# A change to a kernel

A Trainium2 kernel in raw Bass. Each change is traced through the code before it is run; then its result is given, and at the end why.

## The inputs

From the reference program:

~~~python
D_MODEL = 1024
BATCH = 1
SEQ = 256
DEPTH = 1
MIX_WIDTH = D_MODEL
DIFF_WIDTH = MIX_WIDTH // 2
RET_WIDTH = MIX_WIDTH - DIFF_WIDTH
N_DIFF_HEADS = 4
DIFF_V_DIM = DIFF_WIDTH // N_DIFF_HEADS
DIFF_QK_DIM = DIFF_V_DIM // 2
N_RET_HEADS = 4
RET_V_DIM = RET_WIDTH // N_RET_HEADS
RET_QK_DIM = RET_V_DIM // 2
DIFF_QK_COLS = N_DIFF_HEADS * 2 * DIFF_QK_DIM
RET_QK_COLS = N_RET_HEADS * RET_QK_DIM
SPLIT_SIZES = (DIFF_QK_COLS, DIFF_QK_COLS, DIFF_WIDTH, RET_QK_COLS, RET_QK_COLS, RET_WIDTH, RET_WIDTH)
SPLIT_POINTS = (512, 1024, 1536, 1792, 2048, 2560)
IN_COLS = 3072
ROPE_THETA = 500000.0
ROPE_FRACTION = 4
RET_THETA = 10000.0
Q_BLOCK = 128
RET_CHUNK = 128
N_KEYS = 128
N_EXPERTS = N_KEYS * N_KEYS
PEER_HEADS = 8
PEER_TOPK = 16
PEER_KEY_DIM = 256
PEER_TOKEN_BLOCK = 128
EPS = 1e-6
CHUNK = 64
N_MEM = 256
SSD_HEADS = 16
SSD_HEAD_DIM = 64
SSD_D_INNER = SSD_HEADS * SSD_HEAD_DIM
SSD_GROUPS = 4
SSD_STATE = 128
SSD_CONV = 4
MLA_HEADS = 16
MLA_Q_RANK = 384
def setup_inputs(seed=0):
    out = dict(first_inputs(seed))
    for name, value in second_inputs(seed + 1).items():
        if name != "x":
            out[name + "_2"] = value
    return out
def setup_inputs(seed=0):
    import zlib
    import numpy as np
    out = dict(_drawn_inputs(seed))
    spreads = {}
    factors = {'diff_lambda': 4.316,
     'ret_norm_g': 2.926,
     'norm_mix_w_2': 2.935,
     'ssd_conv_b_2': 6.301,
     'ssd_norm_w_2': 4.717,
     'mla_q_norm_w_2': 8.0,
     'mla_kv_norm_w_2': 8.0,
     'norm_memx_w_2': 8.0,
     'norm_mem_w_2': 8.0,
     'norm_ffn_w_2': 4.746,
     'ffn_conv_b_2': 22.305,
     'norm_final_w_2': 7.933,
     'ssd_d_2': 4.82}
    for name, (base, spread) in spreads.items():
        noise = np.random.default_rng([zlib.crc32(name.encode()), seed]).standard_normal(out[name].shape)
        drawn = base * np.exp(spread * noise) if base else spread * noise
        out[name] = __import__('jax').numpy.asarray(drawn.astype(out[name].dtype))
    for name, factor in factors.items():
        out[name] = (out[name] * factor).astype(out[name].dtype)
    return out
~~~

## The kernel

This version passes the check below. Parts that the changes do not touch are left out, as marked.

~~~python
from contextlib import ExitStack
import numpy as np
import concourse.bass as bass
from concourse import mybir
ALU = mybir.AluOpType
ACT = mybir.ActivationFunctionType
F32 = mybir.dt.float32
F32R = mybir.dt.float32r
I32 = mybir.dt.int32
U32 = mybir.dt.uint32
AX = mybir.AxisListType.X
P = 128
T, D = 256, 1024
TT = T // P
# ... lines 15 to 20 stand in the diff
MH, MNOPE, MROPE, MV = 16, 64, 32, 64
MQ = MNOPE + MROPE
DTQ, KVR = 16 + 384, 256 + 32
FF = 2816 // P
NEG = -1.0e30
NR = 3
NS = 3
STAGES = [("w_in", 24), ("w_out", 8), ("queries", 20), ("mem_k", 8), ("mem_v", 8), ("experts", 2 * NK),
          ("z", 8), ("dt_q", 4), ("kv_rope", 4), ("xbc", 16), ("q_up", 5), ("kv_up", 4),
          ("w_out_2", 16), ("mem_q", 8), ("mem_o", 8), ("ffn", 3 * FF)]
SLOT, _n = {}, 0
for _name, _k in STAGES:
    SLOT[_name] = _n
# ... lines 34 to 46 left out
def _steps():
    at, source = {}, []
    def stage(name, slots):
        at[name] = len(source)
        source.extend(slots)
    x = SLOT["experts"]
# ... lines 53 to 57 left out
    order = ["w_in", "w_out", "mem_k", "queries", "mem_v", "experts", "dt_q", "kv_rope", "z", "q_up", "kv_up", "xbc",
             "w_out_2", "mem_q", "mem_o", "ffn"]
    for name in order:
        n = dict(STAGES)[name]
        if name == "experts":
            stage("early_down", down[:EARLY])
            stage("bridge", late[:1])
            stage("early_up", up[:EARLY])
            stage("late", late[1:])
        elif name == "mem_v":
# ... lines 68 to 76 stand in the diff
            stage(name, [SLOT[name] + (k + KD) % (2 * KD) for k in range(2 * KD)])
        elif name == "queries":
            x = SLOT[name]
            q = [x + QUERY_ORDER[i][1] * 5 + QUERY_ORDER[i][2] for i in range(20)]
            values = list(range(SLOT["mem_v"], SLOT["mem_v"] + 8))
            stage(name, q[:19])
            stage("mem_v_first", values[:2])
            stage("last_keys", q[19:])
            stage("mem_v", values[2:])
        else:
            stage(name, range(SLOT[name], SLOT[name] + n))
    return at, source
STEP, SOURCE = _steps()
# ... lines 90 to 99 left out
COPIES = [("w_in", 7, 5), ("mem_k", 8, 0), ("mem_v", 4, 0), ("dt_q", 1, 1), ("kv_rope", 1, 1), ("z", 4, 0),
# ... lines 101 to 129 left out
HALF_AT, AHEAD = (1, 2, 4, 5, 7, 8, 10, 12, 14), 3
HALVES = [(0, 0), (1, 0), (2, 0), (0, 1), (1, 1), (2, 1)] + [(k, t) for k in range(3, KD) for t in range(TT)]
USE = {"experts": 0, "w_out_2": 1, "mem_o": 2, "ffn": 3}
RAW_AT = [(4, 0), (5, 0), (6, 0), (7, 0), (0, 0), (1, 0), (2, 0), (3, 0)]
# ... lines 134 to 140 stand in the diff
def shape_constants():
    f = np.float32
    pos = np.arange(T, dtype=f)
# ... lines 144 to 181 left out
AREA = dict(
    x_scaled=(24576, 26624), squares=(26624, 27648),
    proj=(0, 6144), qk_t=(6144, 9216), decay=(9216, 11264), gate_r=(11264, 12288), e_diff=(12288, 13312),
# ... lines 185 to 198 left out
def two_blocks(nc, weights, consts, cols_in, rows_in, x_in, mem_in, pos_in, out):
    with ExitStack() as ctx:
# ... lines 201 to 208 left out
        h_t = sb("h_hi", [P, KD, T], F32R), sb("h_lo", [P, KD, T], F32R)
# ... lines 210 to 222 left out
        sm = sb("sm", [P, 2, 16])
        rope = sb("rope", [P, 130])
        pos_i = sb("pos_i", [P, TT], I32)
        bank = ctx.enter_context(nc.psum_tensor("bank", [P, 8, 512], F32))
# ... lines 227 to 253 left out
        qk_t = area("qk_t", "p (b t) -> p b t", t=T)
        decay = area("decay", "p (h j i) -> p h j i", h=HD, j=TT)
        gate_r = area("gate_r", "p (t c) -> p t c", t=TT)
        e_diff = area("e_diff", "p (b k) -> p b k", k=T)
# ... lines 258 to 260 left out
        p_ret = area("p_ret", "p (h j i) -> p h j i", h=HD, j=TT)
# ... lines 262 to 291 left out
        s = {name: ctx.enter_context(nc.semaphore(name)) for name in (
            "x_loaded", "x_rest_loaded", "ident_loaded", "cols_loaded", "rows_loaded", "pos_loaded", "later_loaded", "mem_loaded",
            "mixer_half", "mixer_added", "out_stored",
            "keys_copied", "mem_kv_stored", "mem_kv_loaded", "chosen_all", "mem_hi_made", "hi_made", "split", "spent", "phase", "split_act", "split_dve", "lo_made", "gain_loaded", "tri_loaded", "mask_loaded", "act_product", "act_hi_made", "dve_done", "act_done",
# ... lines 296 to 302 stand in the diff
            "gelu_done", "weighed", "spread_weighed", "early_weighed",
            "conv_done", "filter_step", "latents_scaled", "choice_made", "residual_half", "residual_added", "gain_row_loaded", "gain_turned", "mix_gain", "final1_scaled", "mix_scale", "memx_scale", "row_made", "row_copied",
            "xbc_scaled", "gained", "out_ready", "half_ready",
# ... lines 306 to 316 left out
        def wait_slot(pe, n):
            pe.wait_ge(s["split"], n + 1)
# ... lines 319 to 377 left out
        def _(pe):
            def product(out_, a, b, start, stop, **kw):
                pe.matmul(out_, a[0], b[0], start=start, stop=False, **kw)
                pe.matmul(out_, a[0], b[1], start=False, stop=False, **kw)
                return pe.matmul(out_, a[1], b[0], start=False, stop=stop, **kw)
            def both(pair, *index):
                return [x[index] for x in pair]
            def rounded_w(out_, w, b, start):
                pe.matmul(out_, w[0], b[0], start=start, stop=False, skip_group_check=True)
                return pe.matmul(out_, w[0], b[1], start=False, stop=False, skip_group_check=True)
            def rest_w(out_, w, b, stop):
                return pe.matmul(out_, w[1], b[0], start=False, stop=stop, skip_group_check=True)
            def rounded_x(out_, x, w, start):
                pe.matmul(out_, x[0], w[0], start=start, stop=False, skip_group_check=True)
                return pe.matmul(out_, x[1], w[0], start=False, stop=False, skip_group_check=True)
            def rest_x(out_, x, w, stop):
                return pe.matmul(out_, x[0], w[1], start=False, stop=stop, skip_group_check=True)
            def channels_slot(n, out_, src, ready=None):
                wait_rounded(pe, n)
                for k in range(KD):
                    if ready:
                        ready(k)
                    rounded_w(out_, both(w_parts, every, n % NS, slice(k * P, (k + 1) * P)), both(src, every, k, slice(0, T)),
                              start=(k == 0))
                wait_slot(pe, n)
                for k in range(KD):
                    mm = rest_w(out_, both(w_parts, every, n % NS, slice(k * P, (k + 1) * P)), both(src, every, k, slice(0, T)),
# ... lines 405 to 410 stand in the diff
                        rounded_x(bank[:, 2 * t + h, :], both(src, every, k, slice(t * P, (t + 1) * P)),
                                  both(w_parts, every, n % NS, slice(h * 512, (h + 1) * 512)), start=start)
                wait_slot(pe, n)
                for t in range(TT):
                    for h in range(2):
                        mm = rest_x(bank[:, 2 * t + h, :], both(src, every, k, slice(t * P, (t + 1) * P)),
                                    both(w_parts, every, n % NS, slice(h * 512, (h + 1) * 512)), stop=stop)
                        if stop and signal and 2 * t + h < 3:
                            mm.then_inc(s[signal], 1)
                mm.then_inc(s["spent"], 1)
            every = slice(0, P)
            w_parts = (w_hi, w_lo)
# ... lines 423 to 472 left out
            def in_unit(i):
                c, half = i // KD, i % 2
                k0, n = i % KD - half, STEP["w_in"] + i // 2
                x = lambda k, t: both(h_t, every, k, slice(t * P, (t + 1) * P))
                w = lambda k: both(w_parts, every, n % NS, slice((k - k0) * 512, (k - k0) * 512 + 512))
                b = lambda t: bank[:, 2 * (c % 2) + t, :]
                if half == 0:
                    if k0 == 0 and c >= 2:
                        pe.wait_ge(s["copied_act"], c - 1)
                        pe.wait_ge(s["copied_dve"], c - 1)
# ... lines 483 to 494 left out
            def diff_pair(p, to):
                pe.wait_ge(s["in_rotated"], (2, 2, 4, 4, 8, 8)[p])
# ... lines 497 to 508 left out
            mm.then_inc(s["gains_turned"], 1)
            for i in range(8, 20):
                in_unit(i)
            pe.wait_ge(s["gains_copied"], 1)
            diff_pair(0, 4)
            diff_pair(1, 5)
            for i in range(20, 24):
                in_unit(i)
            pe.wait_ge(s["decay_arg"], HD)
            diff_pair(2, 6)
# ... lines 519 to 535 stand in the diff
                    pe.wait_ge(s["diff_out_copied"], u)
                for k in range(2):
                    mm = pe.transpose(bank[:, 6, k * P:(k + 1) * P], a_diff[:, u % 2, k * P:(k + 1) * P], ident)
                mm.then_inc(s["diff_turned"], 1)
            def diff_out(u):
                h, t = units[u]
                pe.wait_ge(s["diff_t_copied"], u + 1)
                for k in range(2):
                    mm = pe.matmul(bank[:, 6, T:T + P], at_diff[:, u % 2, k, :],
                                   proj[:, k, 1024 + h * P:1024 + (h + 1) * P], start=(k == 0), stop=(k == 1))
                mm.then_inc(s["diff_out"], 1)
# ... lines 547 to 557 stand in the diff
                diff_out(u)
            def half_turn(name, source, bank0):
                for p in range(2):
                    for b in (2 * p, 2 * p + 1):
                        for t in range(TT):
# ... lines 563 to 576 stand in the diff
                    for j in range(TT):
                        mm = pe.matmul(bank[:, 6 + t, h * P:(h + 1) * P], p_ret[:, h, j, t * P:(t + 1) * P],
                                       proj[:, j, 2048 + h * P:2048 + (h + 1) * P], start=(j == 0), stop=(j == 1))
                mm.then_inc(s["ret_out"], 1)
# ... lines 581 to 583 left out
            pe.wait_ge(s["copied_act"], 5)
            pe.wait_ge(s["copied_dve"], 5)
            pe.wait_ge(s["norm_scaled"], SCALED["mem"])
            half_turn("mem_a", lambda b, t: mem[:, t, b * P:(b + 1) * P], 0)
            pe.wait_ge(s["turned_out_act"], TURN["qk"][1] + 3)
# ... lines 589 to 607 stand in the diff
                    pe.wait_ge(s["copied_act"], COPY["mem_k"][0] + j - 1)
                channels_slot(n, bank[:, 4 + j % 2, 0:T], mem_t)
            low("mem_b", 3)
            pe.wait_ge(s["head_mixed"], 1)
            half_turn("mix_d", lambda b, t: mix[:, t, b * P:(b + 1) * P], 0)
            mem_key(0)
            pe.wait_ge(s["copied_act"], 7)
# ... lines 615 to 626 stand in the diff
                    pe.wait_ge(s["norm_scaled"], SCALED["ffn"])
                    turn("ffn_norm", lambda b, t: x_scaled[:, t, b * P:(b + 1) * P], KD)
            def values(i):
                c, n = i // 4, VALUE_SLOT[i]
# ... lines 631 to 633 left out
                for half in range(2):
                    k = 2 * (i % 4) + half
                    for t in range(TT):
                        rounded_x(bank[:, 4 + 2 * c + t, :], both(mem_t, every, k, slice(t * P, (t + 1) * P)),
                                  both(w_parts, every, n % NS, slice(half * 512, (half + 1) * 512)), start=(k == 0))
                wait_slot(pe, n)
                for half in range(2):
                    k = 2 * (i % 4) + half
                    for t in range(TT):
                        mm = rest_x(bank[:, 4 + 2 * c + t, :], both(mem_t, every, k, slice(t * P, (t + 1) * P)),
                                    both(w_parts, every, n % NS, slice(half * 512, (half + 1) * 512)), stop=(k == KD - 1))
                mm.then_inc(s["spent"], 1)
            for i, (what, b, at) in enumerate(QUERY_ORDER):
# ... lines 647 to 650 left out
                if what == "query":
# ... lines 652 to 654 left out
                    channels_slot(n, bank[:, j % 3, 0:T], h_t, (lambda k: low("ffn_norm", max(k, 1))) if j == 0 else None)
                else:
                    pe.wait_ge(s["split_dve"], 4 * b + 4)
                    if b == 0:
                        pe.wait_ge(s["copied_act"], COPY["mem_k"][0] + 8)
# ... lines 660 to 662 left out
                    for t in range(TT):
                        for i in range(4):
                            mm = product(bank[:, 4 + 2 * (b % 2) + t, i * P:(i + 1) * P],
                                         both(pq_t, every, 4 * b + i, slice(t * P, (t + 1) * P)),
                                         both(w_parts, every, n % NS, slice(i * P, (i + 1) * P)), start=True, stop=True)
# ... lines 668 to 670 left out
            def early_down(k, c0, c1):
# ... lines 672 to 678 left out
                for c in range(c0, c1):
                    mm = product(bank[:, 4 + k % 3, 0:T], both(w_parts, every, n % NS, slice(c * P, (c + 1) * P)),
                                 both(h_t, every, c, slice(0, T)), start=(c == 0), stop=(c == KD - 1))
                if c1 == KD:
                    mm.then_inc(s["spent"], 1)
            for k in range(E_FIRST - 1):
                if k in (0, 2):
                    pe.wait_ge(s["copied_act"], COPY["mem_v"][0] + 2 + k)
# ... lines 687 to 713 left out
            def down(n, k, u, at=None):
                pe.wait_ge(s["split"], n + 1)
                for c in range(KD):
                    mm = product(bank[:, 4 + u if at is None else at, 0:T], both(w_parts, every, k, slice(c * P, (c + 1) * P)),
                                 both(h_t, every, c, slice(0, T)), start=(c == 0), stop=(c == KD - 1))
                mm.then_inc(s["spent"], 1)
            def up(n, k, u, done, start=False, stop=False):
                pe.wait_ge(s["split"], n + 1)
                pe.wait_ge(s["weighed"], done)
                for t in range(TT):
                    for h in range(2):
                        mm = product(bank[:, 2 * t + h, :], both(act_t, every, u, slice(t * P, (t + 1) * P)),
                                     both(w_parts, every, k, slice(h * 512, (h + 1) * 512)), start=start, stop=stop,
                                     skip_group_check=True)
# ... lines 728 to 734 left out
            X = STEP["late"] - 1
# ... lines 736 to 747 left out
            def up_unit(name, c, depth, k, src, first_block, width, bank0):
                p = c * depth + k
                n, half = STEP[name] + p // 2, p % 2
                x = lambda t: both(src, every, first_block + k, slice(t * P, (t + 1) * P))
                w = both(w_parts, every, n % NS, slice(half * 512, half * 512 + width))
# ... lines 753 to 761 left out
            def panel(name, c, width, bank0, ready=None):
                for i in range(KD // 2):
                    n = STEP[name] + c * (KD // 2) + i
                    x = lambda k, t: both(h_t, every, k, slice(t * P, (t + 1) * P))
                    w = lambda k: both(w_parts, every, n % NS, slice(k % 2 * 512, k % 2 * 512 + width))
# ... lines 767 to 782 left out
            pe.wait_ge(s["copied_act"], c0 + 1)
            pe.wait_ge(s["copied_dve"], d0 + 1)
# ... lines 785 to 789 left out
            def up(i):
                name, c, depth, k = UP[i]
                p = 3 * (name == "kv_up") + c
                if k == 0 and p >= 2:
                    pe.wait_ge(s["copied_act"], q0 + p - 1)
                    pe.wait_ge(s["copied_dve"], p0 + p - 1)
# ... lines 796 to 802 left out
            pe.wait_ge(s["copied_act"], z0 + 4)
# ... lines 804 to 841 left out
            def qk_turn(i, to):
                src = kcat if i % 2 else q
# ... lines 844 to 873 left out
            def out_turn(pair, to):
                pe.wait_ge(s["mla_out_copied"], pair + 1)
# ... lines 876 to 907 left out
            pe.wait_ge(s["copied_act"], COPY["kv_up"][0] + 4)
            pe.wait_ge(s["copied_dve"], COPY["kv_up"][1] + 4)
# ... lines 910 to 1005 left out
            def mem_q(j):
                n = STEP["mem_q"] + j
                if j >= 4 and j % 2 == 0:
                    pe.wait_ge(s["copied_act"], qa + (j - 4) // 2 + 1)
                elif j >= 4:
                    pe.wait_ge(s["copied_dve"], qd + (j - 4) // 2 + 1)
                channels_slot(n, bank[:, j % 4, 0:T], h_t, (lambda k: low("norm_memx", k)) if j == 0 else None)
            def mem_scores(u):
                h, t = xunits[u]
                pe.wait_ge(s["copied_act"], qa + h + 1)
                pe.wait_ge(s["copied_dve"], qd + h + 1)
# ... lines 1017 to 1038 left out
            def mem_o(k):
                n = STEP["mem_o"] + k
                if k == 0:
                    pe.wait_ge(s["copied_act"], qa + 4)
                    pe.wait_ge(s["copied_dve"], qd + 4)
# ... lines 1044 to 1094 left out
            def ffn_down(n, k, u, done, start=False, stop=False):
                pe.wait_ge(s["split"], n + 1)
                pe.wait_ge(s["ffn_act"], done)
                for t in range(TT):
                    for h in range(2):
                        mm = product(bank[:, 2 * t + h, :], both(act_t, every, u, slice(t * P, (t + 1) * P)),
                                     both(w_parts, every, k % NS, slice(h * 512, (h + 1) * 512)), start=start, stop=stop,
                                     skip_group_check=True)
# ... lines 1103 to 1120 left out
        def _(act):
            done = [0]
            def link(ins):
                done[0] += 1
                ins.then_inc(s["act_done"], 1)
                act.wait_ge(s["act_done"], done[0])
# ... lines 1127 to 1131 left out
            def hi_parts(upto):
                for n in range(made[0], upto):
                    width = DTQ if 0 <= n - STEP["dt_q"] < 4 else KVR if 0 <= n - STEP["kv_rope"] < 4 else 512
                    if width < 512:
                        k = n % NS
                        act.wait_ge(loaded[k], 16 * (n // NR + 1))
                        act.wait_ge(s["spent"], n - (NS - 1))
                        nc.scalar.copy(used(w_hi[:, k, :], width), used(ring[:, k, :], width)).then_inc(s["hi_made"], 1)
                    elif n < NS:
                        act.wait_ge(loaded[n], 16)
                        nc.scalar.copy(w_hi[:, n, :], ring[:, n, :]).then_inc(s["hi_made"], 1)
                    else:
                        hi_part(n, n % NS, 16 * (n // NR + 1))
                made[0] = max(made[0], upto)
# ... lines 1146 to 1165 left out
            def norm_sums(which, src):
                for t in range(TT):
                    nc.scalar.activation(squares, src[:, t, :], ACT.Square, accum_out=ssq[:, t:t + 1]).then_inc(s["norm_summed"], 1)
                    act.wait_ge(s["norm_summed"], 2 * which + t + 1)
            def norm(which, src):
                for t in range(TT):
                    nc.scalar.activation(squares, src[:, t, :], ACT.Square, accum_out=ssq[:, t:t + 1]).then_inc(s["norm_summed"], 1)
# ... lines 1173 to 1176 left out
                nc.scalar.mul(x_scaled[:, 0, :], src[:, 0, :], rstd[:, 2:3]).then_inc(s["norm_scaled"], 1)
            def by_tokens(name, depth, widths, dst):
                for c, w in enumerate(widths):
# ... lines 1180 to 1182 left out
                    nc.scalar.copy(dst[:, 0, c * 512:c * 512 + w], bank[:, 2 * (c % 2), 0:w]).then_inc(s["copied_act"], 1)
            def raw_hi(name, at, gain):
                for b in range(KD):
# ... lines 1186 to 1188 left out
                    nc.scalar.mul(h_t[0][:, b, :], bank[:, to, c:c + T], gain(b)).then_inc(s["split_act"], 1)
# ... lines 1190 to 1196 left out
            def by_channels(name, blocks, dst, bank0=0):
                for j in range(0, blocks, 2):
                    hi_parts(STEP[name] + j + 1 + NS)
                    act.wait_ge(s["spent"], STEP[name] + j + 1)
                    nc.scalar.copy(dst[:, j, :], bank[:, bank0 + j % 4, 0:T]).then_inc(s["copied_act"], 1)
# ... lines 1202 to 1206 left out
            for b in range(KD):
# ... lines 1208 to 1210 left out
                nc.scalar.mul(h_t[0][:, b, :], bank[:, to, c:c + T], col("attn_g", b)).then_inc(s["split_act"], 1)
# ... lines 1212 to 1232 left out
            def in_copied(c):
# ... lines 1234 to 1236 left out
                nc.scalar.mul(proj[:, 0, c * 512:(c + 1) * 512], bank[:, 2 * (c % 2), :], rstd[:, 2:3]).then_inc(s["copied_act"], 1)
            def diff_evac(p, at):
                act.wait_ge(s["turned"], TURN["qk"][0] + p + 1)
                nc.scalar.copy(qk_t[:, 2 * p:2 * p + 2, :], bank[:, at, :].rearrange("p (b t) -> p b t", t=T)).then_inc(s["turned_out_act"], 1)
# ... lines 1241 to 1252 left out
            hi_parts(12 + NS)
            in_copied(2)
            diff_evac(2, 6)
# ... lines 1256 to 1262 stand in the diff
            diff_exp(0)
            for u in range(8):
                if u + 1 < 8:
                    diff_exp(u + 1)
                hi_parts(13 + u + NS)
                act.wait_ge(s["diff_turned"], u + 1)
                if u >= 2:
                    act.wait_ge(s["diff_out"], u - 1)
                nc.scalar.copy(at_diff[:, u % 2, :, :], bank[:, 6, 0:T].rearrange("p (k q) -> p k q", k=2))\
                    .then_inc(s["diff_t_copied"], 1)
# ... lines 1273 to 1277 left out
            act.wait_ge(s["diff_out_copied"], 8)
            def diff_squares(t):
                for h in range(HD):
# ... lines 1281 to 1285 left out
            diff_squares(1).then_inc(s["head_squared"], 1)
# ... lines 1287 to 1291 left out
            act.wait_ge(s["head_factor"], 1)
            for t in range(TT):
                for h in range(HD):
                    ins = nc.scalar.mul(mix[:, t, h * P:(h + 1) * P], o_diff[:, t, h * P:(h + 1) * P], stat[:, 24 + 4 * t + h:25 + 4 * t + h])
            ins.then_inc(s["head_mixed"], 1)
            act.wait_ge(s["spent"], STEP["w_in"] + 24)
            for t in range(TT):
                nc.scalar.activation(gate_r[:, t, :], bank[:, 2 + t, :], ACT.Silu, scale=rstd[:, 2 + t:3 + t]).then_inc(s["copied_act"], 1)
            turned_hi("mix_d", h_t, 4, lambda b: stat[:, 96:97], bank0=0)
            hi_parts(25 + NS)
            act.wait_ge(s["ret_centered"], 1)
            for h in range(HD):
                ins = nc.scalar.activation(area("squares")[:, h * P:(h + 1) * P], o_ret[:, 0, h * P:(h + 1) * P], ACT.Square,
                                           accum_out=stat[:, 32 + h:33 + h])
            ins.then_inc(s["head_squared"], 1)
            def mem_k_copied(j):
                act.wait_ge(s["spent"], KEY_SLOT[j] + 1)
                nc.scalar.copy(mk_first[:, j, :], bank[:, 4 + j % 2, 0:T]).then_inc(s["copied_act"], 1)
            mem_k_copied(0)
# ... lines 1311 to 1313 left out
            hi_parts(27 + NS)
            act.wait_ge(s["head_factor"], 2)
            for h in range(HD):
# ... lines 1317 to 1337 stand in the diff
            hi_parts(KEY_SLOT[6] + 1 + NS)
            mem_k_copied(6)
            turned_hi("ffn_norm", h_t, 4, lambda b: col("ffn_g", 4 + b), first=4, skip=4)
            hi_parts(KEY_SLOT[7] + 1 + NS)
            mem_k_copied(7)
# ... lines 1343 to 1351 left out
            for c in range(2):
# ... lines 1353 to 1355 left out
                for t in range(TT):
                    nc.scalar.copy(mv_first[:, t, c * 512:(c + 1) * 512], bank[:, 4 + 2 * c + t, :])\
                        .then_inc(s["copied_act"], 1)
            act.wait_ge(s["copied_act"], COPY["mem_v"][0] + 4)
# ... lines 1360 to 1406 left out
            X = STEP["late"] - 1
# ... lines 1408 to 1452 left out
            nc.scalar.mul(lat[:, 0, 0:DTQ], bank[:, 4, 0:DTQ], late[:, 0:1]).then_inc(s["copied_act"], 1)
# ... lines 1454 to 1456 left out
            nc.scalar.mul(lat[:, 0, 512:512 + KVR], bank[:, 6, 0:KVR], late[:, 0:1]).then_inc(s["copied_act"], 1)
            act.wait_ge(s["copied_act"], COPY["kv_rope"][0] + 1)
            act.wait_ge(s["copied_dve"], COPY["kv_rope"][1] + 1)
# ... lines 1460 to 1475 left out
            for c in range(2):
# ... lines 1477 to 1479 left out
                for t in range(TT):
                    nc.scalar.activation(z[:, t, c * 512:(c + 1) * 512], bank[:, 2 * c + t, :], ACT.Silu, scale=late[:, t:t + 1]).then_inc(s["copied_act"], 1)
# ... lines 1482 to 1485 left out
            def up_copied(p):
# ... lines 1487 to 1494 left out
                if p < 3:
                    nc.scalar.copy(q[:, 0, c * 512:(c + 1) * 512], b).then_inc(s["copied_act"], 1)
                else:
                    b = b.rearrange("p (h c) -> p h c", c=128)
                    nc.scalar.copy(kc(0)[:, 4 * c:4 * c + 4, 0:64], b[:, :, 0:64])
                    nc.scalar.copy(vm(0)[:, 4 * c:4 * c + 4, :], b[:, :, 64:128]).then_inc(s["copied_act"], 1)
# ... lines 1501 to 1527 left out
            def out_hi(pair, at):
                act.wait_ge(s["o_turned"], pair + 1)
# ... lines 1530 to 1604 left out
            def q_copied(j):
                act.wait_ge(s["spent"], STEP["mem_q"] + j + 1)
                nc.scalar.copy(mq_t[:, j, :], bank[:, j % 4, 0:T]).then_inc(s["copied_act"], 1)
            def mem_exp(u):
                act.wait_ge(s["mem_shift"], u + 1)
                b = bank[:, 4 + u % 2, 0:T]
                nc.scalar.activation(b, b, ACT.Exp, bias=sm[:, u % 2, 0:1], scale=late[:, 2 + u % 2:3 + u % 2],
                                     accum_out=sm[:, u % 2, 1:2]).then_inc(s["mem_exp"], 1)
# ... lines 1613 to 1700 left out
        def _(dve):
            v = nc.vector
            done = [0]
            def link(ins):
                done[0] += 1
                ins.then_inc(s["dve_done"], 1)
                dve.wait_ge(s["dve_done"], done[0])
            def signal(name):
# ... lines 1709 to 1733 left out
            def norm(which, src):
# ... lines 1735 to 1739 left out
                v.tensor_scalar(x_scaled[:, 1, :], src[:, 1, :], rstd[:, 3:4], None, ALU.mult).then_inc(s["norm_scaled"], 1)
            def by_tokens(name, depth, widths, dst):
                for c, w in enumerate(widths):
                    p = (c + 1) * depth
                    dve.wait_ge(s["spent"], STEP[name] + (p + 1) // 2)
                    v.tensor_copy(dst[:, 1, c * 512:c * 512 + w], bank[:, 2 * (c % 2) + 1, 0:w]).then_inc(s["copied_dve"], 1)
            def raw_lo(name, at, gain):
                for b in range(KD):
# ... lines 1748 to 1750 left out
                    v.scalar_tensor_tensor(out=h_t[1][:, b, :], in0=bank[:, to, c:c + T], scalar=gain(b), in1=h_t[0][:, b, :].bitcast(F32),
# ... lines 1752 to 1772 left out
            def by_channels(name, blocks, dst, bank0=0):
                for j in range(1, blocks, 2):
                    dve.wait_ge(s["spent"], STEP[name] + j + 1)
                    v.tensor_copy(dst[:, j, :], bank[:, bank0 + j % 4, 0:T]).then_inc(s["copied_dve"], 1)
# ... lines 1777 to 1782 left out
            def rotate(x1, x2, cos, sin, tmp):
                v.tensor_tensor(tmp(0), x1, cos, ALU.mult)
                v.tensor_tensor(tmp(1), x2, sin, ALU.mult)
                v.tensor_tensor(tmp(2), x2, cos, ALU.mult)
                link(v.tensor_tensor(tmp(3), x1, sin, ALU.mult))
                v.tensor_tensor(x1, tmp(0), tmp(1), ALU.subtract)
                link(v.tensor_tensor(x2, tmp(2), tmp(3), ALU.add))
            dve.wait_ge(s["cols_loaded"], 16)
            for b in range(KD):
# ... lines 1792 to 1794 left out
                v.scalar_tensor_tensor(out=h_t[1][:, b, :], in0=bank[:, to, c:c + T], scalar=col("attn_g", b), in1=h_t[0][:, b, :].bitcast(F32),
# ... lines 1796 to 1808 left out
            v.tensor_reduce(lam[:, 0:2], lt, AX, ALU.add).then_inc(s["lambda_products"], 1)
# ... lines 1810 to 1827 left out
            def rotated(c, t, g0, g1, half, cos, sin):
# ... lines 1829 to 1839 left out
                v.tensor_tensor(x2, c_, d, ALU.add).then_inc(s["in_rotated"], 1)
                dve.wait_ge(s["in_rotated"], {0: 1, 1: 3, 3: 5}[c] + (t if c < 2 else 2 * t + g0 // 4))
            def in_copied(c):
# ... lines 1843 to 1845 left out
                v.tensor_scalar(proj[:, 1, c * 512:(c + 1) * 512], bank[:, 2 * (c % 2) + 1, :], rstd[:, 3:4], None, ALU.mult).then_inc(s["copied_dve"], 1)
            def both_copied(c):
                dve.wait_ge(s["copied_dve"], c + 1)
                dve.wait_ge(s["copied_act"], c + 1)
            def diff_evac(p, at):
                dve.wait_ge(s["turned"], TURN["qk"][0] + p + 1)
                v.tensor_copy(qk_t[:, 2 * p:2 * p + 2, :], bank[:, at, :].rearrange("p (b t) -> p b t", t=T)).then_inc(s["turned_out_dve"], 1)
# ... lines 1853 to 1859 left out
            dve.wait_ge(s["gains_turned"], 1)
            v.tensor_copy(stat[:, 96:101], bank[:, 5, 0:5]).then_inc(s["gains_copied"], 1)
# ... lines 1862 to 1864 left out
                rotated(1, t, 0, 8, 8, "cos_d", "sin_d")
            decay_arg(3)
            diff_evac(1, 5)
# ... lines 1868 to 1881 stand in the diff
                v.scalar_tensor_tensor(out=a_diff[:, u % 2, :], in0=b[:, 0:T], scalar=sm[:, u % 2, 6:7],
                                       in1=tmp, op0=ALU.mult, op1=ALU.add).then_inc(s["diff_mixed"], 1)
            def out_copied(u):
                h, t = u // 2, u % 2
                dve.wait_ge(s["diff_out"], u + 1)
                v.tensor_copy(o_diff[:, t, h * P:(h + 1) * P], bank[:, 6, T:T + P]).then_inc(s["diff_out_copied"], 1)
            diff_shift(0)
            diff_mixed(0)
            for u in range(8):
                if u:
                    out_copied(u - 1)
                if u + 1 < 8:
                    diff_shift(u + 1)
# ... lines 1895 to 1900 left out
                if u + 1 < 8:
                    diff_mixed(u + 1)
            out_copied(7)
            diff_evac(5, 5)
            def ret_decayed(h):
                dve.wait_ge(s["ret_scores"], h + 1)
                dve.wait_ge(s["decay_exp"], h + 1)
                v.scalar_tensor_tensor(out=p_ret[:, h, :, :].rearrange("p j i -> p (j i)"), in0=bank[:, 4 + h % 2, :],
                                       scalar=0.125, in1=decay[:, h, :, :].rearrange("p j i -> p (j i)"),
                                       op0=ALU.mult, op1=ALU.mult).then_inc(s["ret_decayed"], 1)
            def head_mean(i):
                c = 32 * i
                dve.wait_ge(s["head_squared"], i + 1)
                v.tensor_scalar(stat[:, c + 8:c + 16], stat[:, c:c + 8], 1.0 / P, EPS, ALU.mult, ALU.add).then_inc(s["head_mean"], 1)
            def head_factor(i):
# ... lines 1916 to 1921 left out
                ins.then_inc(s["head_factor"], 1)
                dve.wait_ge(s["head_factor"], i + 1)
            ret_decayed(0)
            ret_decayed(1)
            turned_lo("mem_a", mem_t, 4, lambda b: col("mem_g", b), bank0=0)
            head_mean(0)
            ret_decayed(2)
            ret_decayed(3)
            head_factor(0)
            turned_lo("mem_b", mem_t, 4, lambda b: col("mem_g", 4 + b), bank0=0, first=4)
            dve.wait_ge(s["ret_out"], HD)
            heads = lambda a: a.rearrange("p (h c) -> p h c", c=P)
            for t in range(TT):
                v.tensor_reduce(stat[:, 64 + 4 * t:68 + 4 * t], heads(bank[:, 6 + t, :]), AX, ALU.add)
            turned_lo("mix_d", h_t, 4, lambda b: stat[:, 96:97], bank0=0)
            signal("head_summed")
            dve.wait_ge(s["head_summed"], 1)
            link(v.tensor_scalar(stat[:, 72:80], stat[:, 64:72], 1.0 / P, None, ALU.mult))
            for t in range(TT):
                v.tensor_tensor(heads(o_ret[:, t, :]), heads(bank[:, 6 + t, :]),
                                stat[:, 72 + 4 * t:76 + 4 * t].unsqueeze(2).broadcast_to([P, HD, P]), ALU.subtract).then_inc(s["ret_centered"], 1)
            dve.wait_ge(s["ret_centered"], 2)
            sq = area("rot")[:, 0:512]
            link(v.tensor_tensor(sq, o_ret[:, 1, :], o_ret[:, 1, :], ALU.mult))
            link(v.tensor_reduce(stat[:, 36:40], heads(sq), AX, ALU.add))
            head_mean(1)
            dve.wait_ge(s["copied_act"], 7)
            for t in range(TT):
                v.tensor_tensor(mix[:, t, 512:1024], o_ret[:, t, :], gate_r[:, t, :], ALU.mult)
            signal("head_gated")
            dve.wait_ge(s["head_gated"], 1)
            head_factor(1)
            x = heads(mix[:, 1, 512:1024])
            v.tensor_tensor(x, x, stat[:, 60:64].unsqueeze(2).broadcast_to([P, HD, P]), ALU.mult).then_inc(s["head_mixed"], 1)
            turned_lo("mix_r", h_t, 4, lambda b: stat[:, 97 + b:98 + b], bank0=6, first=4)
            def trig_arg():
# ... lines 1958 to 1974 left out
                signal("trig_arg")
            for t in range(TT):
                for h in range(2):
# ... lines 1978 to 1984 stand in the diff
            norm(NORMS["ffn"], xres)
            turned_lo("ffn_norm", h_t, KD, lambda b: col("ffn_g", b))
            dve.wait_ge(s["gain_row_loaded"], 16)
# ... lines 1988 to 1996 left out
            def top16(values, top, index, rest):
                link(v.max(top[:, 0:8], values))
                v.max_index(index[:, 0:8], top[:, 0:8], values)
                link(v.match_replace(rest, top[:, 0:8], values, -3.0e38))
                link(v.max(top[:, 8:16], rest))
                v.max_index(index[:, 8:16], top[:, 8:16], rest)
# ... lines 2003 to 2060 left out
            for t in range(TT):
                for f, ch in enumerate(("hi", "lo")):
# ... lines 2063 to 2066 left out
                    link(v.tensor_reduce(chosen[:, 2 * f + t, :], eq, AX, ALU.add))
            for t in range(TT):
                bt = best[:, 8 * t:8 * t + 8, :]
                dve.wait_ge(s["gate_exp"], t + 1)
                link(v.tensor_reduce(gst[:, 16 + t * 8:24 + t * 8], bt, AX, ALU.add))
# ... lines 2072 to 2074 left out
            signal("choice_made")
# ... lines 2076 to 2127 left out
            X = STEP["late"] - 1
# ... lines 2129 to 2162 left out
            v.tensor_scalar(lat[:, 1, 0:DTQ], bank[:, 5, 0:DTQ], late[:, 1:2], None, ALU.mult).then_inc(s["copied_dve"], 1)
            dve.wait_ge(s["copied_dve"], COPY["dt_q"][1] + 1)
            dve.wait_ge(s["copied_act"], COPY["dt_q"][0] + 1)
# ... lines 2166 to 2171 left out
            v.tensor_scalar(lat[:, 1, 512:512 + KVR], bank[:, 7, 0:KVR], late[:, 1:2], None, ALU.mult).then_inc(s["copied_dve"], 1)
# ... lines 2173 to 2200 left out
            def up_copied(p):
# ... lines 2202 to 2208 left out
                if p < 3:
                    v.tensor_copy(q[:, 1, c * 512:(c + 1) * 512], b).then_inc(s["copied_dve"], 1)
                else:
                    b = b.rearrange("p (h c) -> p h c", c=128)
                    v.tensor_copy(kc(1)[:, 4 * c:4 * c + 4, 0:64], b[:, :, 0:64])
                    v.tensor_copy(vm(1)[:, 4 * c:4 * c + 4, :], b[:, :, 64:128]).then_inc(s["copied_dve"], 1)
            def mix_lo(pair):
                dve.wait_ge(s["split_act"], SPLIT["mix_h"] + 2 * pair + 2)
                for b in (2 * pair, 2 * pair + 1):
                    v.scalar_tensor_tensor(out=h_t[1][:, b, :], in0=bank[:, pair, (b % 2) * T:(b % 2 + 1) * T], scalar=col("mix_g", b),
                                           in1=h_t[0][:, b, :].bitcast(F32), op0=ALU.mult, op1=ALU.subtract).then_inc(s["lo_made"], 1)
            qh = lambda t: q[:, t, :].rearrange("p (h c) -> p h c", c=MQ)
            w16 = lambda a: a.unsqueeze(1).broadcast_to([P, MH, 16])
            tmp = lambda i: squares[:, i * 256:(i + 1) * 256].rearrange("p (h c) -> p h c", c=16)
            def rope_products(t):
                if t == 0:
                    dve.wait_ge(s["copied_act"], COPY["q_up"][0] + 3)
                    dve.wait_ge(s["copied_dve"], COPY["q_up"][1] + 3)
# ... lines 2227 to 2294 left out
            def out_lo(pair, at):
                dve.wait_ge(s["split_act"], SPLIT["mla_out"] + 2 * pair + 2)
# ... lines 2297 to 2357 left out
            dve.wait_ge(s["copied_act"], z0 + 4)
# ... lines 2359 to 2388 left out
            def q_copied(j):
                dve.wait_ge(s["spent"], STEP["mem_q"] + j + 1)
                v.tensor_copy(mq_t[:, j, :], bank[:, j % 4, 0:T]).then_inc(s["copied_dve"], 1)
            def mem_shift(u):
                dve.wait_ge(s["mem_scores"], u + 1)
                link(v.tensor_reduce(sm[:, u % 2, 3:4], bank[:, 4 + u % 2, 0:T], AX, ALU.max))
                v.tensor_scalar(sm[:, u % 2, 0:1], sm[:, u % 2, 3:4], late[:, 4 + u % 2:5 + u % 2], None, ALU.mult).then_inc(s["mem_shift"], 1)
            def mem_scaled(u):
# ... lines 2397 to 2400 left out
                v.tensor_scalar(e_x[:, u % 2, :], bank[:, 4 + u % 2, 0:T], sm[:, u % 2, 2:3], None, ALU.mult).then_inc(s["mem_scaled"], 1)
# ... lines 2402 to 2556 left out
~~~

## The check

Each version is built for the chip and then run in the instruction-level simulator with its race detector on. The run must end, and the outputs must be finite and agree with the reference within bounds. A version can fail by a data race, a semaphore race, a deadlock, NaN or inf, wrong values, a read of memory that it has not written, or a refusal by the build. The simulator fills memory that was never written with NaN and refuses most reads of bytes that still belong to an earlier tile. The race detector takes semaphore waits and drains, with what follows from them, as order. Queue order serves between TensorE's matmuls and transposes, except in the row-tile case below; on another engine it does not order a compute instruction's write after an earlier compute instruction's read, whatever the distance. It also counts as data races, when nothing orders them, two engines on one PSUM bank and 32-partition quadrant, reads included; two matmuls from different row tiles of one tiling mode into one bank and quadrant; and two Pool instructions in which different Q7 cores both read or both write the same 16 partitions, the cores being counted from each operand's start partition. A wait on an engine's compute instruction covers its earlier compute instructions. Most reads of SBUF or PSUM bytes last written under another tensor's name are refused, padding included.

## Change 1, to the kernel above

~~~diff
--- before.py
+++ after.py
@@ -15,6 +15,7 @@
 KD = D // P
 EPS = 1e-6
 HD = 4
+SCORES_AT = (4, 5, 0, 4, 5, 4, 2, 5)
 LAMBDA_INIT = 0.2
 PH, TOPK, NK = 8, 16, 128
 SH, SP_, SG = 16, 64, 4
@@ -68,9 +69,11 @@
             continue
         elif name == "w_out":
             stage("mem_k_first", [SLOT["mem_k"]])
-            stage(name, range(SLOT[name], SLOT[name] + n))
+            stage("w_out", range(SLOT[name], SLOT[name] + 4))
+            stage("mem_k_second", [SLOT["mem_k"] + 1, SLOT["mem_k"] + 2])
+            stage("w_out_late", range(SLOT[name] + 4, SLOT[name] + n))
         elif name == "mem_k":
-            stage(name, range(SLOT[name] + 1, SLOT[name] + n))
+            stage(name, range(SLOT[name] + 3, SLOT[name] + n))
         elif name == "xbc":
             stage(name, [SLOT[name] + j for j in XBC])
         elif name == "w_out_2":
@@ -134,7 +137,8 @@
 FIRST_AT = [(4, 0), (5, 0), (6, 0), (7, 0), (2, 0), (2, T), (3, 0), (3, T)]
 SCALED = {"mem": 2, "ffn": 4, "mix": 6}
 QUERY_SLOT = [STEP["queries"] + i for i in range(19)] + [STEP["last_keys"]]
-KEY_SLOT = [STEP["mem_k_first"]] + [STEP["mem_k"] + i for i in range(7)]
+KEY_SLOT = [STEP["mem_k_first"]] + [STEP["mem_k_second"] + i for i in range(2)] + [STEP["mem_k"] + i for i in range(5)]
+OUT_SLOT = [STEP["w_out"] + i for i in range(4)] + [STEP["w_out_late"] + i for i in range(4)]
 VALUE_SLOT = [STEP["mem_v_first"] + i for i in range(2)] + [STEP["mem_v"] + i for i in range(6)]
 MEMX_AT = [(0, 0), (1, 0), (4, 0), (5, 0), (6, 0), (7, 0), (2, 0), (3, 0)]
 NORMS = {"attn": 0, "mem": 1, "ffn": 2, "final1": 3, "mix": 4, "memx": 5, "ffn2": 6, "final2": 7}
@@ -296,7 +300,7 @@
             "norm_summed", "norm_mean", "norm_rooted", "norm_factor", "norm_scaled",
             "turned", "turned_out_act", "turned_out_dve", "copied_act", "copied_dve",
             "lambda_products", "lambda_exp", "decay_arg", "decay_exp",
-            "diff_scores", "diff_shift", "diff_exp", "diff_mixed", "diff_turned", "diff_t_copied", "diff_out", "diff_out_copied", "in_rotated", "gains_turned", "gains_copied", "head_summed", "head_gated", "head_squared", "head_factor", "ret_centered", "head_mixed",
+            "diff_scores", "diff_scores_2", "diff_shift", "diff_exp", "diff_mixed", "diff_turned", "diff_t_copied", "diff_out", "diff_out_copied", "in_rotated", "gains_turned", "gains_copied", "head_summed", "head_gated", "head_squared", "head_factor", "ret_centered", "head_mixed",
             "ret_scores", "ret_decayed", "ret_out", "ret_out_copied",
             "head_mean", "head_root", "gate_shifted", "gate_exp",
             "one_hot_1", "one_hot_2", "spread", "spread_copied",
@@ -405,6 +409,17 @@
                                 stop=(k == KD - 1))
                 mm.then_inc(s["spent"], 1)
             def deep_slot(n, src, k, start, stop, signal=None):
+                if stop:
+                    wait_slot(pe, n)
+                    for t in range(TT):
+                        for h in range(2):
+                            mm = product(bank[:, 2 * t + h, :], both(src, every, k, slice(t * P, (t + 1) * P)),
+                                         both(w_parts, every, n % NS, slice(h * 512, (h + 1) * 512)), start=start, stop=True,
+                                         skip_group_check=True)
+                            if signal and 2 * t + h < 3:
+                                mm.then_inc(s[signal], 1)
+                    mm.then_inc(s["spent"], 1)
+                    return
                 wait_rounded(pe, n)
                 for t in range(TT):
                     for h in range(2):
@@ -519,17 +534,18 @@
             pe.wait_ge(s["turned_out_act"], TURN["qk"][1] + 1)
             diff_pair(3, 4)
             units = [(h, t) for h in range(HD) for t in range(TT)]
-            def diff_scores(u):
+            def diff_scores(u, m):
                 h, t = units[u]
-                if u >= 2:
-                    pe.wait_ge(s["diff_mixed"], u - 1)
-                for m in range(2):
-                    r = slice(m * 64, m * 64 + 64)
-                    mm = pe.matmul(bank[:, 4 + u % 2, m * T:(m + 1) * T], qk_t[r, h, t * P:(t + 1) * P],
-                                   qk_t[r, 4 + h, :], start=True, stop=True)
-                    mm.then_inc(s["diff_scores"], 1)
-                    if m == 0:
-                        pe.wait_ge(s["diff_scores"], 2 * u + 1)
+                if m == 0 and u in (2, 6):
+                    pe.wait_ge(s["copied_act"], 3 + u // 4)
+                    pe.wait_ge(s["copied_dve"], 3 + u // 4)
+                elif m == 0 and u >= 3:
+                    pe.wait_ge(s["diff_mixed"], SCORES_AT.index(SCORES_AT[u], u - 3) + 1)
+                if m == 1:
+                    pe.wait_ge(s["diff_scores"], u + 1)
+                r = slice(m * 64, m * 64 + 64)
+                pe.matmul(bank[:, SCORES_AT[u], m * T:(m + 1) * T], qk_t[r, h, t * P:(t + 1) * P],
+                          qk_t[r, 4 + h, :], start=True, stop=True).then_inc(s["diff_scores_2" if m else "diff_scores"], 1)
             def diff_turn(u):
                 pe.wait_ge(s["diff_mixed"], u + 1)
                 if u:
@@ -547,11 +563,17 @@
             in_unit(24)
             pe.wait_ge(s["turned_out_act"], TURN["qk"][1] + 2)
             pe.wait_ge(s["turned_out_dve"], TURN["qk"][2] + 2)
-            diff_scores(0)
+            diff_scores(0, 0)
+            diff_scores(0, 1)
+            diff_scores(1, 0)
             in_unit(25)
             for u in range(len(units)):
+                if u == 4:
+                    diff_scores(5, 0)
                 if u + 1 < len(units):
-                    diff_scores(u + 1)
+                    diff_scores(u + 1, 1)
+                if u + 2 < len(units) and u != 3:
+                    diff_scores(u + 2, 0)
                 in_unit(26 + 2 * u)
                 diff_turn(u)
                 in_unit(27 + 2 * u)
@@ -563,14 +585,16 @@
                             at = (b % 2) * T + t * P
                             mm = pe.transpose(bank[:, bank0 + p, at:at + P], source(b, t), ident)
                     mm.then_inc(s["turned"], 1)
-            def ret_scores(h):
-                r = slice((h % 2) * 64, (h % 2) * 64 + 64)
-                if h >= 2:
-                    pe.wait_ge(s["ret_decayed"], h - 1)
+            def ret_scores(pair):
+                if pair:
+                    pe.wait_ge(s["ret_decayed"], 2 * pair)
                 for j in range(TT):
-                    mm = pe.matmul(bank[:, 4 + h % 2, j * T:(j + 1) * T], qk_t[r, 10 + h // 2, j * P:(j + 1) * P],
-                                   qk_t[r, 8 + h // 2, :], start=True, stop=True)
-                mm.then_inc(s["ret_scores"], 1)
+                    for e in range(2):
+                        r = slice(e * 64, e * 64 + 64)
+                        mm = pe.matmul(bank[:, 4 + e, j * T:(j + 1) * T], qk_t[r, 10 + pair, j * P:(j + 1) * P],
+                                       qk_t[r, 8 + pair, :], start=True, stop=True)
+                        if j == 1:
+                            mm.then_inc(s["ret_scores"], 1)
             def ret_out(h):
                 pe.wait_ge(s["ret_decayed"], h + 1)
                 for t in range(TT):
@@ -589,19 +613,17 @@
             pe.wait_ge(s["turned_out_dve"], TURN["qk"][2] + 3)
             ret_scores(0)
             in_unit(43)
-            ret_scores(1)
             pe.wait_ge(s["diff_out_copied"], 8)
             for h in range(HD):
                 in_unit(44 + h)
                 ret_out(h)
-                if h + 2 < HD:
-                    ret_scores(h + 2)
                 if h == 1:
+                    ret_scores(1)
                     low("mem_a", 3)
                     half_turn("mem_b", lambda b, t: mem[:, t, 512 + b * P:512 + (b + 1) * P], 0)
             def out_slot(k, ready):
                 low(ready, k % 4)
-                deep_slot(STEP["w_out"] + k, h_t, k, k == 0, k == KD - 1, "mixer_half")
+                deep_slot(OUT_SLOT[k], h_t, k, k == 0, k == KD - 1, "mixer_half")
             def mem_key(j):
                 n = KEY_SLOT[j]
                 if j >= 2:
@@ -615,12 +637,14 @@
             low("mix_d", 3)
             for k in range(4):
                 out_slot(k, "mix_d")
+            mem_key(1)
             pe.wait_ge(s["head_mixed"], 3)
             half_turn("mix_r", lambda b, t: mix[:, t, 512 + b * P:512 + (b + 1) * P], 6)
+            mem_key(2)
             for k in range(4, KD):
                 out_slot(k, "mix_r")
             low("mix_r", 3)
-            for j in range(1, 8):
+            for j in range(3, 8):
                 mem_key(j)
                 if j == 5:
                     pe.wait_ge(s["mixer_added"], 2 * TT)
@@ -1256,7 +1280,7 @@
             def diff_exp(u):
                 act.wait_ge(s["diff_shift"], u + 1)
                 for m in range(2):
-                    b = bank[:, 4 + u % 2, m * T:(m + 1) * T]
+                    b = bank[:, SCORES_AT[u], m * T:(m + 1) * T]
                     ins = nc.scalar.activation(b, b, ACT.Exp, bias=sm[:, u % 2, m:m + 1], scale=0.125,
                                                accum_out=sm[:, u % 2, 2 + m:3 + m])
                 ins.then_inc(s["diff_exp"], 1)
@@ -1317,21 +1341,25 @@
                 x = mix[:, 0, 512 + h * P:512 + (h + 1) * P]
                 ins = nc.scalar.mul(x, x, stat[:, 56 + h:57 + h])
             ins.then_inc(s["head_mixed"], 1)
-            hi_parts(28 + NS)
+            hi_parts(KEY_SLOT[1] + NS)
+            mem_k_copied(1)
             turned_hi("mix_r", h_t, 4, lambda b: stat[:, 97 + b:98 + b], bank0=6, first=4)
+            hi_parts(KEY_SLOT[2] + NS)
             nc.scalar.activation(warm_1[:, :], ident[:, 0:1], ACT.Sqrt)
-            hi_parts(STEP["w_out"] + KD - 1 + NS)
+            hi_parts(OUT_SLOT[4] + NS)
+            mem_k_copied(2)
+            hi_parts(OUT_SLOT[7] + NS)
             for t in range(TT):
                 act.wait_ge(s["mixer_added"], 2 * t + 2)
                 nc.scalar.activation(squares, xres[:, t, :], ACT.Square, accum_out=ssq[:, t:t + 1]).then_inc(s["norm_summed"], 1)
                 act.wait_ge(s["norm_summed"], 2 * NORMS["ffn"] + t + 1)
-                hi_parts(KEY_SLOT[1] + NS + t)
+                hi_parts(KEY_SLOT[3] + NS + t)
             act.wait_ge(s["norm_mean"], NORMS["ffn"] + 1)
             nc.scalar.activation(rstd[:, 0:2], ssq[:, 2:4], ACT.Sqrt).then_inc(s["norm_rooted"], 1)
-            mem_k_copied(1)
+            mem_k_copied(3)
             act.wait_ge(s["norm_factor"], NORMS["ffn"] + 1)
             nc.scalar.mul(x_scaled[:, 0, :], xres[:, 0, :], rstd[:, 2:3]).then_inc(s["norm_scaled"], 1)
-            for j in range(2, 6):
+            for j in range(4, 6):
                 hi_parts(KEY_SLOT[j] + 1 + NS)
                 mem_k_copied(j)
             turned_hi("ffn_norm", h_t, 4, lambda b: col("ffn_g", b))
@@ -1868,14 +1896,15 @@
             in_copied(2)
             diff_evac(3, 4)
             def diff_shift(u):
-                dve.wait_ge(s["diff_scores"], 2 * u + 2)
-                link(v.tensor_reduce(sm[:, u % 2, 4:6], bank[:, 4 + u % 2, :].rearrange("p (m k) -> p m k", m=2), AX, ALU.max))
+                dve.wait_ge(s["diff_scores"], u + 1)
+                dve.wait_ge(s["diff_scores_2"], u + 1)
+                link(v.tensor_reduce(sm[:, u % 2, 4:6], bank[:, SCORES_AT[u], :].rearrange("p (m k) -> p m k", m=2), AX, ALU.max))
                 v.tensor_scalar(sm[:, u % 2, 0:2], sm[:, u % 2, 4:6], -0.125, None, ALU.mult).then_inc(s["diff_shift"], 1)
             def diff_mixed(u):
                 dve.wait_ge(s["diff_exp"], u + 1)
                 if u >= 2:
                     dve.wait_ge(s["diff_turned"], u - 1)
-                b, tmp = bank[:, 4 + u % 2, :], e_diff[:, u % 2, :]
+                b, tmp = bank[:, SCORES_AT[u], :], e_diff[:, u % 2, :]
                 link(v.reciprocal(sm[:, u % 2, 6:8], sm[:, u % 2, 2:4]))
                 link(v.tensor_scalar(sm[:, u % 2, 8:9], sm[:, u % 2, 7:8], lam[:, 5:6], None, ALU.mult))
                 link(v.tensor_scalar(tmp, b[:, T:2 * T], sm[:, u % 2, 8:9], None, ALU.mult))
@@ -1978,7 +2007,7 @@
                     if 2 * t + h < 3:
                         dve.wait_ge(s["mixer_half"], 2 * t + h + 1)
                     else:
-                        dve.wait_ge(s["spent"], STEP["w_out"] + KD)
+                        dve.wait_ge(s["spent"], OUT_SLOT[7] + 1)
                     v.tensor_tensor(xres[:, t, h * 512:(h + 1) * 512], xres[:, t, h * 512:(h + 1) * 512],
                                     bank[:, 2 * t + h, :], ALU.add).then_inc(s["mixer_added"], 1)
             dve.wait_ge(s["mixer_added"], 2 * TT)
~~~

### Trace

1. Hunks in order.
- `SCORES_AT = (4, 5, 0, 4, 5, 4, 2, 5)` sets the differential score bank per unit.
- `_steps`: `w_out` splits 4 + 4 around `mem_k_second` (2 slots); `mem_k` keeps 5.
- `KEY_SLOT` is re-derived and `OUT_SLOT` is new.
- New semaphore `diff_scores_2`.
- `deep_slot` gains a one-pass path when `stop`.
- `diff_scores(u, m)` is issued in halves with new waits.
- The unit loop is re-ordered around those halves.
- `ret_scores(pair)` interleaves two heads on banks 4 and 5.
- Callers of `ret_scores`, `out_slot` and `mem_key` move.
- ACT: `diff_exp` bank; keys 1 and 2 are copied earlier.
- DVE: `diff_shift` and `diff_mixed` banks and waits; the last residual wait uses `OUT_SLOT[7]`.

2. Slots. `w_in` is 0-23, `mem_k_first` 24, `w_out` 25-28, `mem_k_second` 29-30, `w_out_late` 31-34, `mem_k` 35-39, and queries still start at 40. `KEY_SLOT` = 24, 29, 30, 35..39 has 8 entries; `OUT_SLOT` = 25..28, 31..34 has 8. The PE order (key 0, out 0-3, key 1, key 2, out 4-7, keys 3-7) consumes 24..39 in ascending order. The numbering agrees.

3. Score order on PE. The sequence is (0,0), (0,1), (1,0), unit 25; at u=0 (1,1), (2,0); u=1 (2,1), (3,0); u=2 (3,1), (4,0); u=3 (4,1); u=4 (5,0), (5,1), (6,0); u=5 (6,1), (7,0); u=6 (7,1). Every half is issued once. The m=1 wait `diff_scores >= u + 1` finds exactly u+1 m=0 increments issued at that point, so it can only mean its own m=0 half.

4. Does any half overwrite a live bank? The index call gives: u=3 `index(4, 0)`=0, wait 1; u=4 `index(5, 1)`=1, wait 2; u=5 `index(4, 2)`=3, wait 4; u=7 `index(5, 4)`=4, wait 5. Each names the previous unit in that bank, and `diff_mixed` follows both its row halves and the exp. The different row tiles of one bank are ordered by these waits.

5. Bank 0 for unit 2. Chunk 2 (units 16-23) used banks 0 and 1; `copied_act >= 3` covers ACT's read of bank 0. Chunk 4 first writes bank 0 at `in_unit(32)`, in trip u=3. By then PE has passed `diff_turn(2)`, which waits `diff_mixed >= 3`, so unit 2 has left the bank.

6. Bank 2 for unit 6. Chunk 3 ends with unit 31 in trip u=2; (6,0) is issued in trip u=4 behind `copied_act` and `copied_dve` >= 4. Chunk 5 starts with unit 40 in trip u=7, after `diff_turn(6)` waited `diff_mixed >= 7`. The bank lifetime holds. Could the wait for 4 hang? It needs both engines to run `in_copied(3)` before they depend on `diff_turned` 5; those calls lie in left-out lines, so this is not decided here.

7. DVE side: `diff_shift` waits both `diff_scores >= u + 1` and `diff_scores_2 >= u + 1`. Each of these semaphores is incremented from one row half only: rows 0-63 for the first, rows 64-127 for the second. Adjacent instructions of different halves, such as (0,1) then (1,0), therefore never feed one count.

8. `ret_scores`. For pair 0 the order is j=0 e=0, j=0 e=1, j=1 e=0 with an increment, j=1 e=1 with an increment. e=0 reads `qk_t[0:64]` into bank 4; e=1 reads `qk_t[64:128]` into bank 5. Banks differ, so no row-tile bank conflict arises. Pair 1 waits `ret_decayed >= 2`, which frees both banks.

9. Who counts on `ret_scores`? DVE's `ret_decayed(0)` does `dve.wait_ge(s["ret_scores"], h + 1)`, that is 1, then reads bank 4. Either last matmul can raise the semaphore from 0 to 1 if nothing orders them. They are adjacent TensorE instructions from different row tiles, and the stated check says queue order does not serve across row tiles. No wait stands between them.

10. Could an order be claimed anyway? The Trainium skill's TensorE page reports that matmuls were seen to complete in program order, with concurrent tiles in the array. That would make real data right, but the detector's stated rule withdraws queue order across row tiles. Before the change, full-row `in_unit(43)` stood between the heads 0 and 1, and `ret_decayed` waits stood before the later heads; these separations are gone within a pair. So the wait for 1 can be met by the e=1 increment, which covers bank 5 and not the last write into bank 4. Pair 1 repeats it at values 3 and 4.

11. `deep_slot` on stop: `wait_slot` covers both halves of the weights, since the key slots of the query loop already run `product` on both after it alone. `product` adds all three terms and closes the last with `stop=True`; `mixer_half` rises on banks 0, 1, 2 and `spent` on bank 3. DVE's last wait, `OUT_SLOT[7] + 1` = 35, matches.

12. Key copies. Key 1 uses bank 5, free since `ret_out(3)` waited `ret_decayed >= 4`; key 2 uses bank 4 after `copied_act >= 8`, which is key 0. ACT runs `hi_parts(32)` before `mem_k_copied(1)`; part 31 needs spent 29, and slot 28 is spent without ACT's later work. Then `hi_parts(33)`, `hi_parts(34)` need spent 30 and 31, reached by keys 1 and 2. `hi_parts(37)` needs 34, reached by out 6. With `t = 1`, part 38 needs spent 36, from key 3, whose wait is 9 (key 1 copied). No cycle shows. Whether `mk_first` shares bytes with something live is in left-out lines.

13. Weighing. The score banks, slot order and residual path close on printed lines. What remains is the shared `ret_scores` semaphore incremented by two unordered row tiles, while the differential scores use one semaphore per row half. The forecast is that the detector reports a semaphore race at `ret_decayed(0)`'s wait; the hidden `in_copied(3)` placement is a lesser risk of deadlock. Some doubt remains over whether the detector applies the row-tile exception to increments.

Verdict before the run: it fails with a semaphore race (chance of passing: 36 in 100).

### Result

The version passed the check. It also gave the right result on a Trainium2 chip.

## Why change 1 passed

A near version failed with a data race:

~~~text
PsumBankConflict: PSUM bank conflict (core 0): DVE READ(bank) and the earlier PE WRITE(bank) both use PSUM bank 7, partitions 0-31, and nothing orders them: the earlier instruction is PE instruction #252 and engine DVE is only synchronized with PE instructions through #251.
Prior Instruction I-1420 :  PE Matmult wait:S[diff_mixed]>=3 out=[dt.float32@bank_set+3584:[[4096, 128], [1, 256]]] in=[dt.float32@arena_set+7680:[[32768, 64], [1, 256]], dt.float32@arena_set+6784:[[32768, 64], [1, 128]]] start_tensor_calc=True stop_tensor_calc=True tile_size=(64, 128) tile_position=(0, 0)  update:S[diff_scores]++1
[cut]
~~~

From that version to this one:

~~~diff
--- before.py
+++ after.py
@@ -16,5 +16,5 @@
 EPS = 1e-6
 HD = 4
-SCORES_AT = (4, 5, 7)
+SCORES_AT = (4, 5, 0, 4, 5, 4, 2, 5)
 LAMBDA_INIT = 0.2
 PH, TOPK, NK = 8, 16, 128
@@ -537,10 +537,13 @@
             def diff_scores(u, m):
                 h, t = units[u]
-                if m == 0 and u >= 3:
-                    pe.wait_ge(s["diff_mixed"], u - 2)
+                if m == 0 and u in (2, 6):
+                    pe.wait_ge(s["copied_act"], 3 + u // 4)
+                    pe.wait_ge(s["copied_dve"], 3 + u // 4)
+                elif m == 0 and u >= 3:
+                    pe.wait_ge(s["diff_mixed"], SCORES_AT.index(SCORES_AT[u], u - 3) + 1)
                 if m == 1:
                     pe.wait_ge(s["diff_scores"], u + 1)
                 r = slice(m * 64, m * 64 + 64)
-                pe.matmul(bank[:, SCORES_AT[u % 3], m * T:(m + 1) * T], qk_t[r, h, t * P:(t + 1) * P],
+                pe.matmul(bank[:, SCORES_AT[u], m * T:(m + 1) * T], qk_t[r, h, t * P:(t + 1) * P],
                           qk_t[r, 4 + h, :], start=True, stop=True).then_inc(s["diff_scores_2" if m else "diff_scores"], 1)
             def diff_turn(u):
@@ -566,7 +569,9 @@
             in_unit(25)
             for u in range(len(units)):
+                if u == 4:
+                    diff_scores(5, 0)
                 if u + 1 < len(units):
                     diff_scores(u + 1, 1)
-                if u + 2 < len(units):
+                if u + 2 < len(units) and u != 3:
                     diff_scores(u + 2, 0)
                 in_unit(26 + 2 * u)
@@ -1276,5 +1281,5 @@
                 act.wait_ge(s["diff_shift"], u + 1)
                 for m in range(2):
-                    b = bank[:, SCORES_AT[u % 3], m * T:(m + 1) * T]
+                    b = bank[:, SCORES_AT[u], m * T:(m + 1) * T]
                     ins = nc.scalar.activation(b, b, ACT.Exp, bias=sm[:, u % 2, m:m + 1], scale=0.125,
                                                accum_out=sm[:, u % 2, 2 + m:3 + m])
@@ -1894,5 +1899,5 @@
                 dve.wait_ge(s["diff_scores"], u + 1)
                 dve.wait_ge(s["diff_scores_2"], u + 1)
-                link(v.tensor_reduce(sm[:, u % 2, 4:6], bank[:, SCORES_AT[u % 3], :].rearrange("p (m k) -> p m k", m=2), AX, ALU.max))
+                link(v.tensor_reduce(sm[:, u % 2, 4:6], bank[:, SCORES_AT[u], :].rearrange("p (m k) -> p m k", m=2), AX, ALU.max))
                 v.tensor_scalar(sm[:, u % 2, 0:2], sm[:, u % 2, 4:6], -0.125, None, ALU.mult).then_inc(s["diff_shift"], 1)
             def diff_mixed(u):
@@ -1900,5 +1905,5 @@
                 if u >= 2:
                     dve.wait_ge(s["diff_turned"], u - 1)
-                b, tmp = bank[:, SCORES_AT[u % 3], :], e_diff[:, u % 2, :]
+                b, tmp = bank[:, SCORES_AT[u], :], e_diff[:, u % 2, :]
                 link(v.reciprocal(sm[:, u % 2, 6:8], sm[:, u % 2, 2:4]))
                 link(v.tensor_scalar(sm[:, u % 2, 8:9], sm[:, u % 2, 7:8], lam[:, 5:6], None, ALU.mult))
~~~

The decisive choice is which PSUM banks carry the extra score units. This version uses 4, 5, and briefly 0 and 2. Unit 2 takes bank 0 behind `copied_act`/`copied_dve` >= 3; chunk 4 reuses it at unit 32, after `diff_turn(2)` waited for `diff_mixed` 3. Unit 6 takes bank 2 behind both at 4; chunk 5 starts at unit 40, after `diff_turn(6)` waited for 7.

The near version had `SCORES_AT = (4, 5, 7)`. The blamed write waits for `diff_mixed` 3, starts at 3584 = 7 × 512 and reads 6784 = 6144 + 2·256 + 128: unit 5, m = 0, in bank 7. The message, as printed, does not name the DVE read. `diff_shift(5)` waits for `diff_scores` 6, that write's own increment, and `diff_mixed(2)` precedes the write, so likely another DVE reader of bank 7 is meant. PE #251 is likely half (4,1), which `diff_shift(4)` awaits. The new tuple removes bank 7 from the scores; unit 5 moves to bank 4, behind `diff_mixed` 4.

The rule comes from the check and the Trainium skill's PSUM page: two engines on one bank and quadrant need an order. The page's chip hazard is overlap in time; no chip run of the near version is shown.

The trace in hindsight. Steps 9 and 10 went wrong, and step 13 built on them. They took the row-tile exception to let the e=1 increment meet DVE's wait for `ret_scores` 1. The increments sit on adjacent matmuls, e=0 first: `if j == 1: mm.then_inc(s["ret_scores"], 1)`. The Trainium skill's TensorE page says matmuls complete in program order even in different row tiles, and calls a single increment on the last tile sound. The check adds that a wait on an engine's compute instruction covers its earlier compute instructions. So value 1 means bank 4 is finished, and value 2 bank 5; values 3 and 4 repeat that. The pass agrees; that the exception concerns memory accesses rather than increments is likely, not shown separately. Step 10 itself noted the completion order, then set it aside.

The second risk, deadlock at `copied_act`/`copied_dve` 4 in step 6, is absent from the passing run. Steps 4 to 6 traced the bank lifetimes correctly.

To carry over. When attention scores move to extra PSUM banks, check every other user of each bank for the whole interval. For increments on adjacent matmuls of different row tiles, check the documented completion order before calling a shared semaphore racy.
